# A change to a kernel

A Trainium2 kernel in Tile for eight cores. Each change is traced through the code before it is run; then its result is given, and at the end why.

## The inputs

From the reference program:

~~~python
D_MODEL = 1024
BATCH = 1
SEQ = 1024
DEPTH = 1
GRID_W = 64
HG_HEADS = 4
HG_DK = 128
HG_DV = 128
HG_W = HG_HEADS * HG_DK
HG_CHUNK = 64
AT_HEADS = 8
AT_KV_HEADS = 2
AT_GROUP = AT_HEADS // AT_KV_HEADS
AT_HD = 64
AT_W = AT_HEADS * AT_HD
AT_KV_W = AT_KV_HEADS * AT_HD
Q_BLOCK = 128
ROPE_THETA = 10000.0
ROPE_AXIS_DIM = AT_HD // 2
D_FF = 2816
CONV_W = 3
EPS = 1e-6
IN_SIZES = (HG_W, HG_W, HG_W, HG_W, HG_W,
            AT_W, AT_KV_W, AT_KV_W,
            D_MODEL, D_MODEL)
D_IN = int(sum(IN_SIZES))
IN_SPLITS = tuple(int(v) for v in np.cumsum(IN_SIZES)[:-1])
kernel_name = "hybrid_hgrn2_gqa2drope_convffn_encoder"
_first_inputs = setup_float32
_narrow_inputs = setup_float32
~~~

The reference program's inputs, by name, type and shape, before any split over the cores:

~~~text
x: bfloat16 [1, 1024, 1024]
norm1_g: bfloat16 [1, 1024]
w_in: bfloat16 [1, 1024, 5376]
hg_lb_fwd: bfloat16 [2, 512]
hg_lb_bwd: bfloat16 [2, 512]
hg_onorm_g: bfloat16 [1, 128]
q_norm_g: bfloat16 [1, 64]
k_norm_g: bfloat16 [1, 64]
w_branch_a: bfloat16 [1, 512, 1024]
w_branch_b: bfloat16 [1, 512, 1024]
w_out: bfloat16 [1, 1024, 1024]
norm2_g: bfloat16 [1, 1024]
w_up: bfloat16 [1, 1024, 5632]
conv_w: bfloat16 [1, 3, 5632]
conv_b: bfloat16 [1, 5632]
w_down: bfloat16 [1, 2816, 1024]
~~~

## The kernel

This version passes the check below.

~~~python
from contextlib import ExitStack
import ml_dtypes
import numpy as np
import concourse.bass as bass
from concourse import mybir
BF = mybir.dt.bfloat16
FH = mybir.dt.float16
F32 = mybir.dt.float32
U8 = mybir.dt.uint8
AF = mybir.ActivationFunctionType
OP = mybir.AluOpType
AX = mybir.AxisListType
EPS = 1e-6
GROUPS = [list(range(8))]
def input_shard_spec():
    return {}
def _tables():
    bf = ml_dtypes.bfloat16
    eye = np.eye(128, dtype=np.float32)
    perm = np.stack([eye, eye[::-1]]).astype(bf)
    pos = np.arange(1024)
    inv = 10000.0 ** (-np.arange(0, 32, 2, dtype=np.float32) / 32.0)
    trig = []
    for d in range(2):
        t = pos if d == 0 else 1023 - pos
        cols = []
        for p in (t // 64, t % 64):
            ang = p.astype(np.float32)[:, None] * inv[None, :]
            cols.append((np.cos(ang), np.sin(ang)))
        cos = np.concatenate([cols[0][0], cols[0][0], cols[1][0], cols[1][0]], axis=1)
        sin = np.concatenate([-cols[0][1], cols[0][1], -cols[1][1], cols[1][1]], axis=1)
        cs = np.stack([cos, sin], axis=1)
        trig.append(cs.reshape(8, 128, 128).transpose(1, 0, 2).reshape(128, 1024))
    trig = np.stack(trig).astype(np.float16)
    hm = np.ones((8, 130), np.float32)
    hm[0, 0] = 0
    hm[7, 129] = 0
    core = np.concatenate([hm, (np.arange(8) % 2)[:, None].astype(np.float32)], axis=1).astype(bf)
    p = np.arange(128)
    amask = ((p[:, None] <= p[None, :]) & (p[:, None] // 64 == p[None, :] // 64)).astype(np.uint8)
    return perm, trig, core, amask
def kernel(tc, ins, outs):
    nc = tc.nc
    out = outs[0]
    pid = nc.partition_id()
    dirv = pid % 2
    head = pid // 2
    kvh = pid // 4
    perm_np, trig_np, core_np, amask_np = _tables()
    perm_d = nc.inline_tensor(perm_np, "c_perm")
    trig_d = nc.inline_tensor(trig_np, "c_trig")
    core_d = nc.inline_tensor(core_np, "c_core")
    amask_d = nc.inline_tensor(amask_np, "c_amask")
    x = ins["x"][0]
    w_in = ins["w_in"][0]
    w_up = ins["w_up"][0]
    w_down = ins["w_down"][0]
    V, S, G, T, Y = nc.vector, nc.scalar, nc.gpsimd, nc.tensor, nc.sync
    with ExitStack() as es:
        P = es.enter_context(tc.sbuf_pool(name="P", bufs=1))
        W = es.enter_context(tc.sbuf_pool(name="W", bufs=10))
        esP = ExitStack()
        PS = esP.enter_context(tc.psum_pool(name="PS", bufs=1))
        NB = {"s1": 2, "s2": 2, "pv": 1, "b1": 2, "gx": 1}
        def bank(shape, name="pb", tag="b1"):
            return PS.tile(shape, F32, name=name, tag=tag, bufs=NB[tag])
        esA = ExitStack()
        A = esA.enter_context(tc.sbuf_pool(name="A", bufs=1))
        esX = ExitStack()
        X = esX.enter_context(tc.sbuf_pool(name="X", bufs=1))
        perm = P.tile([128, 128], BF, name="perm")
        ident = P.tile([128, 128], BF, name="ident")
        S.dma_start(out=perm[:], in_=perm_d[bass.ds(dirv, 1), :, :].rearrange("a p f -> p (a f)"))
        S.dma_start(out=ident[:], in_=perm_d[0])
        nident = P.tile([128, 128], BF, name="nident")
        xt = [X.tile([128, 1024], BF, name="xt%d" % i) for i in range(8)]
        win = X.tile([128, 8, 576], BF, name="win")
        def xload(i):
            Y.dma_start(out=xt[i][:], in_=x[bass.ds((dirv * (7 - 2 * i) + i) * 128, 128), :])
        def wcols(dst0, off, n):
            Y.dma_start(out=win[:, :, dst0:dst0 + n],
                        in_=w_in[:, bass.ds(off, n)].rearrange("(k p) c -> p k c", p=128))
        for i in range(4):
            xload(i)
        wcols(256, 2560 + pid * 64, 64)
        wcols(320, 3072 + kvh * 64, 64)
        wcols(384, 512 + head * 128, 128)
        wcols(512, 3200 + kvh * 64, 64)
        for i in range(4, 8):
            xload(i)
        wcols(0, 1024 + dirv * 512 + head * 128, 128)
        xo = X.tile([128, 1024], BF, name="xo")
        xh = X.tile([2, 1024], BF, name="xh")
        Y.dma_start(out=xo[:], in_=x[bass.ds(pid * 128, 128), :])
        Y.dma_start(out=xh[0:1, :], in_=x[bass.ds((pid * 128 + 1023) % 1024, 1), :])
        Y.dma_start(out=xh[1:2, :], in_=x[bass.ds((pid * 128 + 128) % 1024, 1), :])
        wcols(128, head * 128, 128)
        vrow = P.tile([128, 3, 128], BF, name="vrow")
        V.memset(vrow[0:32, 0, :], 0.0)
        epsc = P.tile([128, 1], F32, name="epsc")
        V.memset(epsc[:], EPS)
        S.dma_start(out=vrow[0:8, 0, :], in_=ins["norm1_g"][0].rearrange("(r f) -> r f", f=128))
        S.preload_act_table_set("natural_log_exp_and_others")
        G.dma_start(out=vrow[16:18, 0, :], in_=ins["hg_lb_fwd"][:, bass.ds(head * 128, 128)])
        G.dma_start(out=vrow[18:20, 0, :], in_=ins["hg_lb_bwd"][:, bass.ds(head * 128, 128)])
        G.dma_start(out=vrow[20:21, 0, :], in_=ins["hg_onorm_g"][:, :])
        G.dma_start(out=vrow[8:16, 0, :], in_=ins["norm2_g"][0].rearrange("(r f) -> r f", f=128))
        gqk = P.tile([128, 2, 64], BF, name="gqk")
        G.dma_start(out=gqk[:, 0, :], in_=ins["q_norm_g"][0:1, :].to_broadcast([128, 64]))
        G.dma_start(out=gqk[:, 1, :], in_=ins["k_norm_g"][0:1, :].to_broadcast([128, 64]))
        trig = A.tile([128, 8, 2, 64], FH, name="trig")
        G.dma_start(out=trig[:], in_=trig_d[bass.ds(dirv, 1), :, :].rearrange("a p (t c d) -> p (a t) c d", t=8, c=2))
        corec = P.tile([128, 131], BF, name="corec")
        G.dma_start(out=corec[:], in_=core_d[bass.ds(pid, 1), :].to_broadcast([128, 131]))
        amask = P.tile([128, 128], U8, name="amask")
        G.dma_start(out=amask[:], in_=amask_d[:, :])
        G.dma_start(out=vrow[0:44, 1, :], in_=ins["conv_w"][0, 0].rearrange("(r f) -> r f", f=128))
        G.dma_start(out=vrow[44:88, 1, :], in_=ins["conv_w"][0, 1].rearrange("(r f) -> r f", f=128))
        G.dma_start(out=vrow[0:44, 2, :], in_=ins["conv_w"][0, 2].rearrange("(r f) -> r f", f=128))
        G.dma_start(out=vrow[44:88, 2, :], in_=ins["conv_b"][0].rearrange("(r f) -> r f", f=128))
        def wtile():
            return W.tile([128, 4096], BF, name="wt", tag="wt")
        gp = []
        for i in range(5):
            t = wtile()
            tv = t[:].rearrange("p (k c) -> p k c", k=8)
            c0 = (2048, 4352, 4864, 3328, 3840)[i]
            Y.dma_start(out=tv, in_=w_in[:, c0:c0 + 512].rearrange("(k p) c -> p k c", p=128))
            gp.append(tv)
        wa = wtile()[:].rearrange("p (k c) -> p k c", k=4)
        Y.dma_start(out=wa, in_=ins["w_branch_a"][0].rearrange("(k p) c -> p k c", p=128))
        wb = []
        wbv = ins["w_branch_b"][0].rearrange("(j o p) c -> o p j c", o=2, p=64)
        for o in range(2):
            t = wtile()[:].rearrange("p (k c) -> p k c", k=4)
            Y.dma_start(out=t[0:64], in_=wbv[o])
            wb.append(t)
        wo = []
        for o in range(2):
            t = wtile()[:].rearrange("p (k c) -> p k c", k=4)
            Y.dma_start(out=t, in_=ins["w_out"][0][o * 512:(o + 1) * 512, :].rearrange("(k p) c -> p k c", p=128))
            wo.append(t)
        wu, wd = [None] * 11, [None] * 6
        def load_up(i, t):
            t = t.rearrange("p (k g c) -> p k g c", k=8, g=2)
            for g in range(2):
                c0 = g * 2816 + i * 256
                Y.dma_start(out=t[:, :, g, :], in_=w_up[:, c0:c0 + 256].rearrange("(k p) c -> p k c", p=128))
            wu[i] = t
        def load_down(i, t):
            n = 4 if i < 5 else 2
            t = t.rearrange("p (k c) -> p k c", k=4)
            Y.dma_start(out=t[:, 0:n], in_=w_down[i * 512:i * 512 + n * 128, :].rearrange("(k p) c -> p k c", p=128))
            wd[i] = t
        ffn_order = []
        for i in range(6):
            ffn_order += [(load_up, 2 * i)] + ([(load_up, 2 * i + 1)] if i < 5 else []) + [(load_down, i)]
        onesm = P.tile([128, 128], BF, name="onesm")
        G.memset(onesm[:], 1.0 / 1024)
        onesh = P.tile([128, 128], BF, name="onesh")
        G.memset(onesh[:], 1.0 / 128)
        rmask = A.tile([128, 1024], BF, name="rmask")
        G.memset(rmask[:], 1.0)
        G.memset(rmask[:].rearrange("p (n c) -> p n c", c=64)[:, :, 0:1], 0.0)
        def rsqrt(dst, src, scale=1.0):
            S.activation(dst, src, AF.Ln, scale=scale, bias=epsc[:])
            S.activation(dst, dst, AF.Exp, scale=-0.5)
        uT = P.tile([128, 8, 1024], FH, name="uT", tag="uT")
        stat = A.tile([128, 16], F32, name="stat")
        permr = A.tile([128, 8, 128], FH, name="permr")
        vec = P.tile([128, 24], F32, name="vec")
        g1c, g2c, onc = vec[:, 0:8], vec[:, 8:16], vec[:, 20:21]
        corf = P.tile([128, 131], F32, name="corf")
        hmask, dflag = corf[:, 0:130], corf[:, 130:131]
        lbd = P.tile([128, 8], F32, name="lbd")
        lb, omlb, nomlb = lbd[:, 4:5], lbd[:, 5:6], lbd[:, 6:7]
        sg = A.tile([128, 1024], F32, name="sg")
        qh = A.tile([128, 1024], BF, name="qh")
        tok = A.tile([128, 8, 384], FH, name="tok")
        G.memset(tok[:, :, 320:384], 1.0)
        def sq_act(i):
            jk = A.tile([128, 1024], BF, name="jka", tag="ep")
            S.activation(jk[:], xt[i][:], AF.Square, accum_out=stat[:, i:i + 1])
        def sq_dve(i):
            jk = A.tile([128, 1024], BF, name="jkv", tag="en")
            V.scalar_tensor_tensor(out=jk[:], in0=xt[i][:], scalar=1.0, in1=xt[i][:],
                                   op0=OP.mult, op1=OP.mult, accum_out=stat[:, i:i + 1])
        def rs(i, n):
            rsqrt(stat[:, 8 + i:8 + i + n], stat[:, i:i + n], 1.0 / 1024)
            for ii in range(i, i + n):
                V.tensor_scalar(out=permr[:, ii, :], in0=perm[:], scalar1=stat[:, 8 + ii:9 + ii], scalar2=None, op0=OP.mult)
        def tr(hf):
            for k in range(8):
                pt = bank([128, 512], "tps", "s1" if k % 2 else "s2")
                for q in range(4):
                    T.matmul(pt[:, q * 128:(q + 1) * 128], lhsT=xt[hf * 4 + q][:, k * 128:(k + 1) * 128],
                             rhs=permr[:, hf * 4 + q, :], start=True, stop=True)
                dst = uT[:, k, hf * 512:(hf + 1) * 512]
                if k % 2 == 0:
                    S.activation(dst, pt[:], AF.Copy, scale=g1c[:, k:k + 1])
                else:
                    V.tensor_scalar(out=dst, in0=pt[:], scalar1=g1c[:, k:k + 1], scalar2=None, op0=OP.mult)
        def tokproj(i):
            pp = bank([128, 320], "pp")
            for k in range(8):
                T.matmul(pp[:], lhsT=uT[:, k, i * 128:(i + 1) * 128], rhs=win[:, k, 256:576], start=(k == 0), stop=(k == 7))
            S.activation(tok[:, i, 0:320], pp[:], AF.Copy)
        def proj(hf, w0, tag):
            pf = bank([128, 512], "pf", tag)
            for k in range(8):
                T.matmul(pf[:], lhsT=win[:, k, w0:w0 + 128], rhs=uT[:, k, hf * 512:(hf + 1) * 512],
                         start=(k == 0), stop=(k == 7))
            return pf
        with tc.manual_schedule(engines={mybir.EngineType.Activation, mybir.EngineType.DVE, mybir.EngineType.PE}):
            sq_act(0)
            sq_dve(1)
            sq_act(2)
            vps = bank([128, 32], "vps", "gx")
            T.matmul(vps[:, 0:32], lhsT=vrow[0:32, 0, :], rhs=ident[0:32, 0:32], start=True, stop=True)
            sq_dve(3)
            V.tensor_copy(out=vec[:], in_=vps[:, 0:24])
            rs(0, 4)
            tr(0)
            sq_act(4)
            sq_dve(5)
            tokproj(0)
            tokproj(1)
            sq_act(6)
            sq_dve(7)
            rs(4, 4)
            tokproj(2)
            V.tensor_copy(out=corf[:], in_=corec[:])
            V.tensor_sub(out=lbd[:, 0:1], in0=vec[:, 16:17], in1=vec[:, 17:18])
            V.tensor_sub(out=lbd[:, 1:2], in0=vec[:, 18:19], in1=vec[:, 19:20])
            V.tensor_sub(out=lbd[:, 2:3], in0=lbd[:, 1:2], in1=lbd[:, 0:1])
            V.scalar_tensor_tensor(out=lbd[:, 4:5], in0=lbd[:, 2:3], scalar=dflag, in1=lbd[:, 0:1], op0=OP.mult, op1=OP.add)
            V.tensor_scalar(out=lbd[:, 5:6], in0=lbd[:, 4:5], scalar1=-1.0, scalar2=None, op0=OP.mult)
            tr(1)
            tokproj(3)
        def sigmoid_exp(dst, src, tmp, scale=-1.0):
            S.activation(tmp, src, AF.Exp, scale=scale)
            S.activation(tmp, tmp, AF.Ln, bias=1.0)
            S.activation(dst, tmp, AF.Exp, scale=-1.0)
        sigmoid_exp(lbd[:, 4:6], lbd[:, 4:6], lbd[:, 0:2])
        V.tensor_scalar(out=lbd[:, 6:7], in0=lbd[:, 5:6], scalar1=-1.0, scalar2=None, op0=OP.mult)
        gl = A.tile([128, 1024], F32, name="gl", tag="gl")
        for hf in range(2):
            sl = slice(hf * 512, (hf + 1) * 512)
            pf = proj(hf, 0, "gx" if hf else "pv")
            sigmoid_exp(sg[:, sl], pf[:], gl[:, sl])
        xT = P.tile([128, 8, 130], BF, name="xT")
        for q in range(4):
            pt = bank([128, 2, 128], "xtp", "gx")
            for j in range(2):
                k = q * 2 + j
                T.matmul(pt[:, j, :], lhsT=xo[:, k * 128:(k + 1) * 128], rhs=ident[:], start=True, stop=True)
            V.tensor_copy(out=xT[:, q * 2:q * 2 + 2, 1:129], in_=pt[:])
        pt = bank([128, 8, 2], "xhp", "gx")
        for k in range(8):
            T.matmul(pt[:, k, :], lhsT=xh[0:2, k * 128:(k + 1) * 128], rhs=ident[0:2, 0:2], start=True, stop=True)
        V.tensor_copy(out=xT[:, :, 0:130:129], in_=pt[:])
        uO = P.tile([128, 8, 130], FH, name="uO")
        sqo = X.tile([128, 8, 130], BF, name="sqo")
        G.tensor_tensor(out=sqo[:], in0=xT[:], in1=xT[:], op=OP.mult)
        G.tensor_tensor(out=uO[:], in0=xT[:], in1=g1c.unsqueeze(2).to_broadcast([128, 8, 130]), op=OP.mult)
        ps = bank([128, 130], "rpso", "gx")
        for k in range(8):
            T.matmul(ps[:], lhsT=onesm[:], rhs=sqo[:, k, :], start=(k == 0), stop=(k == 7))
        ro = X.tile([128, 130], FH, name="ro")
        rof = X.tile([128, 130], F32, name="rof")
        S.activation(rof[:], ps[:], AF.Ln, bias=epsc[:])
        S.activation(ro[:], rof[:], AF.Exp, scale=-0.5)
        V.tensor_tensor(out=uO[:], in0=uO[:], in1=ro[:].unsqueeze(1).to_broadcast([128, 8, 130]), op=OP.mult)
        for i in range(4, 8):
            tokproj(i)
        pqs = [proj(0, 128, "pv"), proj(1, 128, "s1")]
        vps = bank([128, 176], "vps2", "gx")
        T.matmul(vps[:, 0:88], lhsT=vrow[0:88, 1, :], rhs=ident[0:88, 0:88], start=True, stop=True)
        T.matmul(vps[:, 88:176], lhsT=vrow[0:88, 2, :], rhs=ident[0:88, 0:88], start=True, stop=True)
        cvec = P.tile([128, 176], F32, name="cvec")
        S.activation(cvec[:], vps[:], AF.Copy)
        cwc = [cvec[:, 0:44], cvec[:, 44:88], cvec[:, 88:132]]
        cbc = cvec[:, 132:176]
        cg = A.tile([128, 8, 2, 64], FH, name="cg")
        sgn = A.tile([128, 8, 2, 64], FH, name="sgn")
        for c in range(2):
            G.tensor_tensor(out=cg[:, :, c, :], in0=trig[:, :, 0, :],
                            in1=gqk[:, c:c + 1, :].to_broadcast([128, 8, 64]), op=OP.mult)
            for ax in range(2):
                for hh in range(2):
                    d0 = ax * 32 + hh * 16
                    s0 = ax * 32 + (1 - hh) * 16
                    G.tensor_tensor(out=sgn[:, :, c, d0:d0 + 16], in0=trig[:, :, 1, d0:d0 + 16],
                                    in1=gqk[:, c:c + 1, s0:s0 + 16].to_broadcast([128, 8, 16]), op=OP.mult)
        G.tensor_scalar(out=nident[:], in0=ident[:], scalar1=-1.0, scalar2=None, op0=OP.mult)
        qT = A.tile([65, 1024], FH, name="qT")
        kT = A.tile([65, 1024], FH, name="kT")
        G.memset(kT[64:65, :], 1.0)
        for hf in range(2):
            ts = slice(hf * 4, hf * 4 + 4)
            qk = tok[:, ts, 0:128]
            qsq = A.tile([128, 4, 128], BF, name="qsq", tag="qsq", bufs=2)
            V.tensor_tensor(out=qsq[:], in0=qk, in1=qk, op=OP.mult)
            qms = A.tile([128, 8], F32, name="qms", tag="qms", bufs=2)
            V.tensor_reduce(out=qms[:], in_=qsq[:].rearrange("p t (c d) -> p (t c) d", d=64), axis=AX.X, op=OP.add)
            rsqrt(qms[:], qms[:], 1.0 / 64)
            qm2 = qms[:].rearrange("p (t c) -> p t c", c=2)
            V.tensor_scalar(out=qm2[:, :, 0:1], in0=qm2[:, :, 0:1], scalar1=0.125, scalar2=None, op0=OP.mult)
            qn = A.tile([128, 4, 128], FH, name="qn", tag="qn", bufs=2)
            V.tensor_tensor(out=qn[:].rearrange("p t (c d) -> p t c d", d=64),
                            in0=qk.rearrange("p t (c d) -> p t c d", d=64),
                            in1=qm2.unsqueeze(3).to_broadcast([128, 4, 2, 64]), op=OP.mult)
            r1 = A.tile([128, 4, 128], FH, name="r1", tag="r1", bufs=2)
            V.tensor_tensor(out=r1[:], in0=qn[:], in1=cg[:, ts].rearrange("p t c d -> p t (c d)"), op=OP.mult)
            r2 = A.tile([128, 4, 128], FH, name="r2", tag="qsq", bufs=2)
            qn5 = qn[:].rearrange("p t (x h d) -> p (t x) h d", h=2, d=16)
            r25 = r2[:].rearrange("p t (x h d) -> p (t x) h d", h=2, d=16)
            sg5 = sgn[:, ts].rearrange("p t c (x h d) -> p (t c x) h d", h=2, d=16)
            for hh in range(2):
                V.tensor_tensor(out=r25[:, :, hh, :], in0=qn5[:, :, 1 - hh, :], in1=sg5[:, :, hh, :], op=OP.mult)
            qr = A.tile([128, 4, 128], FH, name="qr", tag="qn", bufs=2)
            V.tensor_tensor(out=qr[:], in0=r1[:], in1=r2[:], op=OP.add)
            for c, dstt in ((1, kT), (0, qT)):
                pt = bank([64, 512], "qkp", "s1" if c else "s2")
                for j in range(4):
                    T.matmul(pt[:, j * 128:(j + 1) * 128], lhsT=qr[:, j, c * 64:(c + 1) * 64], rhs=ident[:],
                             start=True, stop=True)
                S.activation(dstt[0:64, hf * 512:(hf + 1) * 512], pt[:], AF.Copy)
        S.activation(gl[:], sg[:], AF.Ln, scale=omlb, bias=lb)
        kk = A.tile([128, 1024], BF, name="kk")
        G.tensor_scalar(out=kk[:], in0=sg[:], scalar1=nomlb, scalar2=omlb, op0=OP.mult, op1=OP.add)
        bc = A.tile([128, 1024], F32, name="bc")
        V.tensor_tensor_scan(out=bc[:], data0=rmask[:], data1=gl[:], initial=0.0, op0=OP.mult, op1=OP.add)
        b3 = bc[:].rearrange("p (n c) -> p n c", c=64)
        bm = A.tile([128, 16, 64], F32, name="bm", tag="gl")
        V.tensor_tensor(out=bm[:], in0=b3, in1=b3[:, :, 31:32].to_broadcast([128, 16, 64]), op=OP.subtract)
        al = A.tile([128, 16], F32, name="al")
        V.tensor_tensor(out=al[:, 0:15].unsqueeze(2), in0=bm[:, 0:15, 63:64], in1=b3[:, 1:16, 31:32], op=OP.add)
        S.activation(al[:, 0:15], al[:, 0:15], AF.Exp)
        ep = A.tile([128, 1024], BF, name="ep", tag="ep")
        en = A.tile([128, 1024], BF, name="en", tag="en")
        bmf = bm[:].rearrange("p n c -> p (n c)")
        S.activation(en[:], bmf, AF.Exp, scale=-1.0)
        kd = A.tile([128, 1024], BF, name="kd")
        V.tensor_tensor(out=kd[:], in0=kk[:], in1=en[:], op=OP.mult)
        for hf in range(2):
            sl = slice(hf * 512, (hf + 1) * 512)
            sq_ = A.tile([128, 512], F32, name="sq_", tag="ep" if hf else "sq_")
            sigmoid_exp(sq_[:], pqs[hf][:], sq_[:])
            V.tensor_tensor(out=qh[:, sl], in0=pqs[hf][:], in1=sq_[:], op=OP.mult)
        S.activation(ep[:], bmf, AF.Exp)
        qd = A.tile([128, 1024], BF, name="qd")
        G.tensor_tensor(out=qd[:], in0=qh[:], in1=ep[:], op=OP.mult)
        esX.close()
        PT = esA.enter_context(tc.sbuf_pool(name="PT", bufs=1))
        graw = P.tile([128, 20, 130], BF, name="graw")
        gsig = P.tile([128, 20, 130], BF, name="gsig")
        og = P.tile([128, 4, 130], BF, name="og")
        SIG0 = 7
        def gate_units():
            n = 0
            for i in range(5):
                for c2 in range(2):
                    pg = bank([128, 2, 130], "pg", "gx" if n % 2 == 0 or 4 <= n < SIG0 else "pv")
                    for j in range(2):
                        c = c2 * 2 + j
                        for k in range(8):
                            T.matmul(pg[:, j, :], lhsT=gp[i][:, k, c * 128:(c + 1) * 128], rhs=uO[:, k, :],
                                     start=(k == 0), stop=(k == 7))
                    g0 = (0, 12, 16, 4, 8)[i] + c2 * 2
                    if n < SIG0:
                        S.activation(graw[:, g0:g0 + 2, :], pg[:], AF.Copy)
                    else:
                        S.activation(gsig[:, g0:g0 + 2, :], pg[:], AF.Sigmoid)
                    n += 1
                    yield
        units = gate_units()
        def fill():
            next(units, None)
        nmx = PT.tile([128, 2, 8], F32, name="nmx")
        nmb = PT.tile([128, 8], FH, name="nmb")
        aT = PT.tile([64, 1026], BF, name="aT")
        G.memset(aT[:, 0:1026:1025], 0.0)
        rden = PT.tile([64, 1024], F32, name="rden")
        def smax(i, hf):
            ps = bank([128, 512], "smax", "s1")
            T.matmul(ps[:], lhsT=qT[0:64, i * 128:(i + 1) * 128],
                     rhs=kT[0:64, hf * 512:(hf + 1) * 512], start=True, stop=True)
            V.tensor_reduce(out=nmx[:, hf, i:i + 1], in_=ps[:], axis=AX.X, op=OP.max)
        def putmax(hq):
            ts = slice(hq * 4, hq * 4 + 4)
            V.tensor_tensor(out=nmb[:, ts], in0=nmx[:, 0, ts], in1=nmx[:, 1, ts], op=OP.max)
            pm = bank([128, 512], "pm", "s2")
            for j in range(4):
                i = hq * 4 + j
                T.matmul(pm[64:65, j * 128:(j + 1) * 128], lhsT=nmb[:, i:i + 1], rhs=nident[:], start=True, stop=True)
            S.activation(qT[64:65, hq * 512:(hq + 1) * 512], pm[64:65, :], AF.Copy)
        def sexp(hq, kt):
            ps = bank([128, 512], "sexp", "s2")
            T.matmul(ps[:], lhsT=kT[:, kt * 128:(kt + 1) * 128], rhs=qT[:, hq * 512:(hq + 1) * 512], start=True, stop=True)
            pe = PT.tile([128, 512], FH, name="pe", tag="pe", bufs=6)
            S.activation(pe[:], ps[:], AF.Exp)
            return pe
        def pvmm(pv, kt, pe):
            T.matmul(pv[:], lhsT=tok[:, kt, 256:384], rhs=pe[:], start=(kt == 0), stop=(kt == 7))
        def attdiv(hq, pv):
            sl = slice(hq * 512, (hq + 1) * 512)
            S.activation(rden[:, sl], pv[64:128, :], AF.Ln)
            e = S.activation(rden[:, sl], rden[:, sl], AF.Exp, scale=-1.0)
            V.tensor_tensor(out=aT[:, 1 + hq * 512:1 + (hq + 1) * 512], in0=pv[0:64, :], in1=rden[:, sl], op=OP.mult)
            return e.ins
        kdT = PT.tile([128, 8, 128], BF, name="kdT")
        asb = PT.tile([128, 8, 128], BF, name="asb")
        tn = PT.tile([128, 16, 128], BF, name="tn")
        oT = PT.tile([128, 1026], BF, name="oT")
        G.memset(asb[:], 0.0)
        G.memset(oT[:, 0:1026:1025], 0.0)
        def kdt(q):
            pt = bank([128, 4, 128], "kdp")
            for j in range(4):
                i = q * 4 + j
                T.matmul(pt[:, j, :], lhsT=kd[:, i * 128:(i + 1) * 128], rhs=ident[:], start=True, stop=True)
            S.activation(kdT[:, q * 4:q * 4 + 4, :], pt[:], AF.Copy)
        def intra(q):
            pa = bank([128, 4, 128], "pa")
            for j in range(4):
                sl = slice((q * 4 + j) * 128, (q * 4 + j + 1) * 128)
                T.matmul(pa[:, j, :], lhsT=kd[:, sl], rhs=qd[:, sl], start=True, stop=True)
            V.copy_predicated(out=asb[:, q * 4:q * 4 + 4, :], mask=amask[:].unsqueeze(1).to_broadcast([128, 4, 128]), data=pa[:])
        pu = {}
        def umm(q):
            for o in range(2):
                pu[q, o] = bank([128, 4, 128], "pu%d" % o)
            for j in range(8):
                n = q * 8 + j
                if n < 15:
                    hp = (n % 2) * 64
                    T.matmul(pu[q, n % 2][:, j // 2, :], lhsT=kdT[hp:hp + 64, n // 2, :], rhs=tok[hp:hp + 64, n // 2, 128:256],
                             start=True, stop=True)
        wsts = []
        def state(n):
            wst = PT.tile([128, 128], F32, name="wst", tag="wst", bufs=5)
            src = pu[n // 8, n % 2][:, (n % 8) // 2, :]
            if n == 0:
                V.tensor_copy(out=wst[:], in_=src)
            else:
                V.scalar_tensor_tensor(out=wst[:], in0=wsts[-1][:], scalar=al[:, n - 1:n], in1=src,
                                       op0=OP.mult, op1=OP.add)
            if n % 2:
                G.tensor_scalar(out=tn[:, n + 1, :], in0=wst[:], scalar1=al[:, n:n + 1], scalar2=None, op0=OP.mult)
            else:
                S.activation(tn[:, n + 1, :], wst[:], AF.Copy, scale=al[:, n:n + 1])
            wsts.append(wst)
        def omm(hf):
            po = bank([128, 512], "po")
            for j in range(4):
                i = hf * 4 + j
                T.matmul(po[:, j * 128:(j + 1) * 128], lhsT=tok[:, i, 128:256], rhs=asb[:, i, :],
                         start=(j == 0), stop=False, skip_group_check=True)
            for j in range(8):
                n = hf * 8 + j
                if n:
                    T.matmul(po[:, j * 64:(j + 1) * 64], lhsT=tn[:, n, :], rhs=qd[:, n * 64:(n + 1) * 64],
                             start=False, stop=(j == 7), skip_group_check=True)
            S.activation(oT[:, 1 + hf * 512:1 + (hf + 1) * 512], po[:], AF.Copy)
        snd = P.tile([128, 8, 130], BF, name="snd")
        recv = P.tile([128, 8, 130], BF, name="recv")
        sndb = P.tile([64, 8, 130], BF, name="sndb")
        recvb = P.tile([64, 8, 130], BF, name="recvb")
        def put(sn, src, i, eng):
            slot = dirv * (7 - 2 * i) + i
            eng.tensor_copy(out=sn[:, bass.ds(slot, 1), :], in_=src[:, i * 128:i * 128 + 130].unsqueeze(1))
        with tc.manual_schedule(engines={mybir.EngineType.PE, mybir.EngineType.DVE}):
            kdt(0)
            kdt(1)
            fill()
            fill()
            for i in range(4):
                smax(i, 0)
                smax(i, 1)
                if i < 3:
                    fill()
            putmax(0)
            intra(0)
            intra(1)
            umm(0)
            pv = bank([128, 512], "pv0", "pv")
            pes = []
            for kt in range(8):
                pes.append(sexp(0, kt))
                smax(4 + kt // 2, kt % 2)
                if kt:
                    pvmm(pv, kt - 1, pes[kt - 1])
                if kt >= 4:
                    state(kt - 4)
            putmax(1)
            for n in range(4, 8):
                state(n)
            pvmm(pv, 7, pes[7])
            umm(1)
            attdiv(0, pv)
            for n in range(8, 15):
                state(n)
            for i in range(3):
                put(sndb, aT, i, V)
            pv = bank([128, 512], "pv1", "pv")
            pes = []
            for kt in range(8):
                pes.append(sexp(1, kt))
                if kt:
                    pvmm(pv, kt - 1, pes[kt - 1])
                if kt in (2, 4):
                    fill()
            omm(0)
            pvmm(pv, 7, pes[7])
            omm(1)
            last_exp = attdiv(1, pv)
            for i in range(3, 8):
                put(sndb, aT, i, V)
        for i in range(8):
            put(snd, oT, i, G)
        for sn, rc in ((snd, recv), (sndb, recvb)):
            with tc.collective(replica_groups=GROUPS, shared_outs=[rc[:]], sems=1) as cc:
                (rsem,) = cc.sems
                inc = cc.remote_dma_broadcast_einops(rc[:], sn[:], remote_sem=rsem, rearrange="R p S f -> S p R f")
                cc.wait_inc(rsem, inc, acquire=[rc[:]])
        with tc.issue_after(last_exp), tc.manual_schedule(engines={mybir.EngineType.Activation}):
            S.activation(gsig[:, 0:6, :], graw[:, 0:6, :], AF.Sigmoid)
            S.activation(gsig[:, 12:20, :], graw[:, 12:20, :], AF.Sigmoid)
            for _ in units:
                pass
            S.preload_act_table_set("natural_log_exp_and_others")
        esA.close()
        esP.close()
        PS = es.enter_context(tc.psum_pool(name="PB", bufs=1))
        NB = {"b1": 5, "gx": 1, "pd": 2}
        ut2 = P.tile([128, 2, 4096], BF, name="ut2", tag="uT")
        W2 = es.enter_context(tc.sbuf_pool(name="W2", bufs=5))
        gate_dma = P.tile([64, 8], BF, name="gate_dma")
        with tc.manual_schedule(engines={mybir.EngineType.SP}):
            for i, (ld, a) in enumerate(ffn_order):
                if i == 6:
                    Y.dma_start(out=gate_dma[:], in_=recvb[:, :, 0])
                if i < 2:
                    ld(a, ut2[:, i, :])
                elif 7 <= i < 12:
                    ld(a, W2.tile([128, 4096], BF, name="wt2", tag="wt2")[:])
                else:
                    ld(a, wtile()[:])
        B = es.enter_context(tc.sbuf_pool(name="B", bufs=1))
        with tc.manual_schedule(engines={mybir.EngineType.Activation}):
            oh = B.tile([128, 4, 130], BF, name="oh")
            rv = recv[:].rearrange("p (h d) f -> p h d f", d=2)
            V.tensor_tensor(out=oh[:], in0=rv[:, :, 0, 0:130], in1=rv[:, :, 1, 129::-1], op=OP.add)
            V.scalar_tensor_tensor(out=og[:], in0=graw[:, 0:4, :], scalar=onc, in1=gsig[:, 0:4, :], op0=OP.mult, op1=OP.mult)
            sga, sgb = gsig[:, 4:12, :], gsig[:, 12:20, :]
            osq = B.tile([128, 4, 130], BF, name="osq")
            S.activation(osq[:], oh[:], AF.Square)
            ors = B.tile([128, 4, 130], F32, name="ors")
            oa = B.tile([128, 4, 130], BF, name="oa")
            for q in range(2):
                ps = bank([128, 2, 130], "ops")
                T.matmul(ps[:], lhsT=onesh[:], rhs=osq[:, q * 2:q * 2 + 2, :], start=True, stop=True)
                rsqrt(ors[:, q * 2:q * 2 + 2, :], ps[:])
            ohg = B.tile([128, 4, 130], BF, name="ohg")
            V.tensor_tensor(out=ohg[:], in0=oh[:], in1=og[:], op=OP.mult)
            V.tensor_tensor(out=oa[:], in0=ohg[:], in1=ors[:], op=OP.mult)
            mT = B.tile([128, 8, 130], BF, name="mT")
            tbs = []
            for c2 in range(4):
                pb_ = bank([128, 2, 130], "yb")
                for j in range(2):
                    c = c2 * 2 + j
                    for s in range(8):
                        rhs = recvb[:, s, :] if s % 2 == 0 else recvb[:, s, 129::-1]
                        T.matmul(pb_[:, j, :], lhsT=wb[s % 2][0:64, s // 2, c * 128:(c + 1) * 128], rhs=rhs,
                                 start=(s == 0), stop=(s == 7))
                tb = B.tile([128, 2, 130], F32, name="tb", tag="tb", bufs=4)
                V.tensor_tensor(out=tb[:], in0=pb_[:], in1=sgb[:, c2 * 2:c2 * 2 + 2, :], op=OP.mult)
                tbs.append(tb)
            for c2 in range(4):
                pa_ = bank([128, 2, 130], "ya")
                for j in range(2):
                    c = c2 * 2 + j
                    for k in range(4):
                        T.matmul(pa_[:, j, :], lhsT=wa[:, k, c * 128:(c + 1) * 128], rhs=oa[:, k, :],
                                 start=(k == 0), stop=(k == 3))
                ta = B.tile([128, 2, 130], F32, name="ta", tag="ta", bufs=2)
                V.tensor_tensor(out=ta[:], in0=pa_[:], in1=sga[:, c2 * 2:c2 * 2 + 2, :], op=OP.mult)
                V.tensor_tensor(out=mT[:, c2 * 2:c2 * 2 + 2, :], in0=ta[:], in1=tbs[c2][:], op=OP.add)
            x2 = B.tile([128, 8, 130], F32, name="x2")
            x2b = B.tile([128, 8, 128], BF, name="x2b")
            hn = B.tile([128, 8, 130], FH, name="hn")
            sq2 = B.tile([128, 8, 130], BF, name="sq2")
            rp = bank([128, 130], "rp", "gx")
            for c2 in range(4):
                ps = bank([128, 2, 130], "wo")
                for j in range(2):
                    c = c2 * 2 + j
                    for k in range(8):
                        T.matmul(ps[:, j, :], lhsT=wo[k // 4][:, k % 4, c * 128:(c + 1) * 128], rhs=mT[:, k, :],
                                 start=(k == 0), stop=(k == 7))
                cs = slice(c2 * 2, c2 * 2 + 2)
                V.tensor_tensor(out=x2[:, cs, :], in0=ps[:], in1=xT[:, cs, :], op=OP.add)
                S.activation(sq2[:, cs, :], x2[:, cs, :], AF.Square)
                G.tensor_tensor(out=hn[:, cs, :], in0=x2[:, cs, :], in1=g2c[:, cs].unsqueeze(2).to_broadcast([128, 2, 130]), op=OP.mult)
                G.tensor_copy(out=x2b[:, cs, :], in_=x2[:, cs, 1:129])
            for k in range(8):
                T.matmul(rp[:], lhsT=onesm[:], rhs=sq2[:, k, :], start=(k == 0), stop=(k == 7))
            rf = B.tile([128, 130], F32, name="rf")
            rsqrt(rf[:], rp[:])
            rh = B.tile([128, 130], FH, name="rh")
            V.tensor_tensor(out=rh[:], in0=rf[:], in1=hmask, op=OP.mult)
            for q in range(2):
                V.tensor_tensor(out=hn[:, q * 4:q * 4 + 4, :], in0=hn[:, q * 4:q * 4 + 4, :],
                                in1=rh[:].unsqueeze(1).to_broadcast([128, 4, 130]), op=OP.mult)
            S.preload_act_table_set("silu_and_others")
        hh_ = B.tile([128, 22, 128], BF, name="hh")
        def down(j, hf):
            T.matmul(pd[hf][:], lhsT=hh_[:, j, :], rhs=wd[j // 4][:, j % 4, hf * 512:(hf + 1) * 512],
                     start=False, stop=(j == 21), skip_group_check=True)
        pd = [bank([128, 512], "pd%d" % hf, "pd") for hf in range(2)]
        for hf in range(2):
            for c in range(4):
                T.matmul(pd[hf][:, c * 128:(c + 1) * 128], lhsT=x2b[:, hf * 4 + c, :], rhs=ident[:],
                         start=(c == 0), stop=False, skip_group_check=True)
        for j in range(22):
            ps = bank([128, 2, 130], "up")
            for g in range(2):
                for k in range(8):
                    T.matmul(ps[:, g, :], lhsT=wu[j // 2][:, k, g, (j % 2) * 128:(j % 2) * 128 + 128], rhs=hn[:, k, :],
                             start=(k == 0), stop=(k == 7))
            cv = []
            for g in range(2):
                ct = g * 22 + j
                c0 = B.tile([128, 128], F32, name="c0", tag="c0", bufs=4)
                S.activation(c0[:], ps[:, g, 0:128], AF.Identity, scale=cwc[0][:, ct:ct + 1], bias=cbc[:, ct:ct + 1])
                c1 = B.tile([128, 128], F32, name="c1", tag="c1", bufs=4)
                V.scalar_tensor_tensor(out=c1[:], in0=ps[:, g, 1:129], scalar=cwc[1][:, ct:ct + 1], in1=c0[:],
                                       op0=OP.mult, op1=OP.add)
                c2 = B.tile([128, 128], F32, name="c2", tag="c2", bufs=4)
                V.scalar_tensor_tensor(out=c2[:], in0=ps[:, g, 2:130], scalar=cwc[2][:, ct:ct + 1], in1=c1[:],
                                       op0=OP.mult, op1=OP.add)
                cv.append(c2)
            sl_ = B.tile([128, 128], F32, name="sl_", tag="sl_", bufs=3)
            S.activation(sl_[:], cv[1][:], AF.Silu)
            G.tensor_tensor(out=hh_[:, j, :], in0=cv[0][:], in1=sl_[:], op=OP.mult)
            down(j, 0)
        osb = B.tile([128, 2, 512], BF, name="osb")
        everyt = P.tile([128, 2, 8, 512], BF, name="every", tag="uT")
        everyh = [everyt[:, hf] for hf in range(2)]
        outv = out[0].rearrange("(r p) f -> p r f", p=128)
        for hf in range(2):
            if hf == 1:
                for j in range(22):
                    down(j, 1)
            if hf == 0:
                S.activation(osb[:, 0, :], pd[0][:], AF.Copy)
            else:
                V.tensor_copy(out=osb[:, 1, :], in_=pd[1][:])
            eh = everyh[hf]
            with tc.collective(replica_groups=GROUPS, shared_outs=[eh], sems=1) as cc:
                (rs,) = cc.sems
                inc = cc.remote_dma_broadcast_einops(eh, osb[:, hf, :], remote_sem=rs, repeat="R p f -> S p R f")
                cc.wait_inc(rs, inc, acquire=[eh])
            Y.dma_start(out=outv[:, :, hf * 512:(hf + 1) * 512], in_=eh)
~~~

## The check

Each version is built for the chip and then run in the instruction-level simulator with its race detector on. The run must end, and the outputs must be finite and agree with the reference within bounds. A version can fail by a data race, a semaphore race, a deadlock, NaN or inf, wrong values, a read of memory that it has not written, or a refusal by the build. The simulator fills memory that was never written with NaN and refuses most reads of bytes that still belong to an earlier tile. Tile gives a tile its slot at its first write; tiles of one tag take their slots in the order in which the code first writes them, while other ready work may be reordered; a deadlock over slots is found when the kernel is built.

## Change 1, to the kernel above

~~~diff
--- before.py
+++ after.py
@@ -129,12 +129,8 @@
             gp.append(tv)
         wa = wtile()[:].rearrange("p (k c) -> p k c", k=4)
         Y.dma_start(out=wa, in_=ins["w_branch_a"][0].rearrange("(k p) c -> p k c", p=128))
-        wb = []
-        wbv = ins["w_branch_b"][0].rearrange("(j o p) c -> o p j c", o=2, p=64)
-        for o in range(2):
-            t = wtile()[:].rearrange("p (k c) -> p k c", k=4)
-            Y.dma_start(out=t[0:64], in_=wbv[o])
-            wb.append(t)
+        wb = wtile()[:].rearrange("p (k c) -> p k c", k=4)
+        Y.dma_start(out=wb, in_=ins["w_branch_b"][0].rearrange("(k p) c -> p k c", p=128))
         wo = []
         for o in range(2):
             t = wtile()[:].rearrange("p (k c) -> p k c", k=4)
@@ -293,8 +289,10 @@
                     G.tensor_tensor(out=sgn[:, :, c, d0:d0 + 16], in0=trig[:, :, 1, d0:d0 + 16],
                                     in1=gqk[:, c:c + 1, s0:s0 + 16].to_broadcast([128, 8, 16]), op=OP.mult)
         G.tensor_scalar(out=nident[:], in0=ident[:], scalar1=-1.0, scalar2=None, op0=OP.mult)
-        qT = A.tile([65, 1024], FH, name="qT")
-        kT = A.tile([65, 1024], FH, name="kT")
+        qT = A.tile([128, 1024], FH, name="qT")
+        kT = A.tile([128, 1024], FH, name="kT")
+        G.memset(qT[64:128, :], 0.0)
+        G.memset(kT[64:128, :], 0.0)
         G.memset(kT[64:65, :], 1.0)
         for hf in range(2):
             ts = slice(hf * 4, hf * 4 + 4)
@@ -384,8 +382,8 @@
         rden = PT.tile([64, 1024], F32, name="rden")
         def smax(i, hf):
             ps = bank([128, 512], "smax", "s1")
-            T.matmul(ps[:], lhsT=qT[0:64, i * 128:(i + 1) * 128],
-                     rhs=kT[0:64, hf * 512:(hf + 1) * 512], start=True, stop=True)
+            T.matmul(ps[:], lhsT=qT[:, i * 128:(i + 1) * 128],
+                     rhs=kT[:, hf * 512:(hf + 1) * 512], start=True, stop=True)
             V.tensor_reduce(out=nmx[:, hf, i:i + 1], in_=ps[:], axis=AX.X, op=OP.max)
         def putmax(hq):
             ts = slice(hq * 4, hq * 4 + 4)
@@ -481,6 +479,7 @@
                 if i < 3:
                     fill()
             putmax(0)
+            fill()
             intra(0)
             intra(1)
             umm(0)
@@ -539,11 +538,11 @@
         gate_dma = P.tile([64, 8], BF, name="gate_dma")
         with tc.manual_schedule(engines={mybir.EngineType.SP}):
             for i, (ld, a) in enumerate(ffn_order):
-                if i == 6:
+                if i == 7:
                     Y.dma_start(out=gate_dma[:], in_=recvb[:, :, 0])
                 if i < 2:
                     ld(a, ut2[:, i, :])
-                elif 7 <= i < 12:
+                elif 8 <= i < 13:
                     ld(a, W2.tile([128, 4096], BF, name="wt2", tag="wt2")[:])
                 else:
                     ld(a, wtile()[:])
@@ -566,15 +565,18 @@
             V.tensor_tensor(out=ohg[:], in0=oh[:], in1=og[:], op=OP.mult)
             V.tensor_tensor(out=oa[:], in0=ohg[:], in1=ors[:], op=OP.mult)
             mT = B.tile([128, 8, 130], BF, name="mT")
+            rb = B.tile([128, 4, 130], BF, name="rb")
+            rbv = recvb[:].rearrange("p (h d) f -> p h d f", d=2)
+            S.activation(rb[0:64, :, :], rbv[:, :, 0, :], AF.Copy)
+            V.tensor_copy(out=rb[64:128, :, :], in_=rbv[:, :, 1, 129::-1])
             tbs = []
             for c2 in range(4):
                 pb_ = bank([128, 2, 130], "yb")
                 for j in range(2):
                     c = c2 * 2 + j
-                    for s in range(8):
-                        rhs = recvb[:, s, :] if s % 2 == 0 else recvb[:, s, 129::-1]
-                        T.matmul(pb_[:, j, :], lhsT=wb[s % 2][0:64, s // 2, c * 128:(c + 1) * 128], rhs=rhs,
-                                 start=(s == 0), stop=(s == 7))
+                    for k in range(4):
+                        T.matmul(pb_[:, j, :], lhsT=wb[:, k, c * 128:(c + 1) * 128], rhs=rb[:, k, :],
+                                 start=(k == 0), stop=(k == 3))
                 tb = B.tile([128, 2, 130], F32, name="tb", tag="tb", bufs=4)
                 V.tensor_tensor(out=tb[:], in0=pb_[:], in1=sgb[:, c2 * 2:c2 * 2 + 2, :], op=OP.mult)
                 tbs.append(tb)
~~~

### Trace

1. Hunks in order.
 - `wb`: two half-height `wt` tiles become one full-height tile, so 9 tiles precede the FFN loads in the 10-slot tag.
 - `qT`, `kT`: 65 to 128 partitions, with two new memsets on rows 64–127.
 - `smax`: contracts over 128 rows instead of 64.
 - A new `fill()` after `putmax(0)`: one more gate unit is drawn inside the PE/DVE manual block. It touches PSUM tags `gx`/`pv` and ScalarE.
 - FFN loads: the gate DMA moves from i=6 to i=7, and the `W2` range becomes 8..12.
 - `rb`: a new B tile [128,4,130], filled by ScalarE and VectorE. The branch-b matmuls run 4 trips with K=128.

2. Does the `wb` row order agree? The old view `(j o p)` with o=2, p=64 puts weight row j*128+o*64+p in `wb[o][p, j]`. The new view `(k p)` puts row k*128+p in `wb[p, k]`, so partitions 0–63 are o=0 and 64–127 are o=1. `rb[0:64, k]` takes slot 2k, and `rb[64:128, k]` takes slot 2k+1 reversed by `129::-1`. The old loop paired slot s with `wb[s % 2]` at `s // 2`. For k=0: slots 0 and 1; for k=3: slots 6 and 7. The sums are equal.

3. Are the extra rows of `qT` and `kT` written before they are read? `G.memset(qT[64:128, :], 0.0)` and its `kT` twin cover rows 64–127, then `kT[64:65]` becomes 1.0. Rows 0–63 are written by `S.activation(dstt[0:64, ...])` for both halves. Everything `smax` and `sexp` read has a writer.

4. Does row 64 disturb `smax`? It adds `qT[64]` times 1. `smax(0..3)` reads columns 0–511 before `putmax(0)` writes row 64 there, so the term is 0. `smax(4..7)`, run at kt=0..7, reads columns 512–1023, which `putmax(1)` writes only after that loop. The term is 0 again; rows 65–127 are zero times zero. In `sexp` row 64 carries the negated maximum as before.

5. The added `fill()`: which units are drawn, and on which banks? The tag is `"gx" if n % 2 == 0 or 4 <= n < SIG0 else "pv"` with `SIG0 = 7`.
 - The first two fills: n=0 `gx`, n=1 `pv`.
 - In the i loop, i=0,1,2: n=2 `gx`, n=3 `pv`, n=4 `gx`.
 - New fill after `putmax(0)`: n=5, and 4<=5<7, so `gx`.
 - Second attention loop, `if kt in (2, 4)`: kt=2 draws n=6 (`gx`); kt=4 draws n=7.
 For n=7, 7%2=1 and 4<=7<7 is false, so it takes `pv`. Formerly the same places drew n=5 and n=6, both `gx`, and n=7..9 ran after the block.

6. Is a `pv` slot free at kt=4? `NB` gives `"pv": 1`. `pv = bank([128, 512], "pv1", "pv")` is made before the loop and first written by `pvmm(pv, 0, pes[0])` at kt=1, once `attdiv(0, pv)` has released pv0. At kt=2 and kt=3 it accumulates again. At kt=4 the order is `sexp(1,4)`, `pvmm(pv, 3, ...)`, then `fill()`: n=7's first matmul must give its `pg` tile the only `pv` slot while pv1 holds it.

7. Can pv1 be released while that matmul waits? Its release needs all its accessors: `pvmm` 4..7 and the reads in `attdiv(1, pv)`. `pvmm(pv, 4, ...)` is issued on PE at kt=5, and `pvmm(pv, 7, ...)` after `omm(0)`. The block is `tc.manual_schedule(engines={mybir.EngineType.PE, mybir.EngineType.DVE})`, so PE keeps the code's order and these stand behind n=7's matmul. The cycle is: n=7 matmul waits for the pv1 release; the release waits for `pvmm` 4..7 and `attdiv(1)`; those matmuls wait behind n=7 on PE. Tile's slot allocation sees this at build time.

8. Could another order open the cycle? Giving n=7 the slot before pv1 would contradict first-write order within the tag, since pv1 is first written at kt=1 and n=7 at kt=4. Postponing n=7 would break the manual PE order. The name `pv` in `pvmm` still denotes pv1, so no accessor has gone. Neither escape is available.

9. The sigmoid at n=7 would also bring `AF.Sigmoid` into the middle of the exponentials. The Trainium skill's ScalarE page says the back end places the needed table load, so that alone costs time. The later sigmoid of `graw` rows 0–5 and 12–19 covers g0 of n=0..6 (0, 2, 12, 14, 16, 18, 4), and n=7 writes `gsig` 6:8 directly. Values would agree if it ran.

10. FFN slots: i=2 takes the tenth `wt` slot, i=3..6 take four gate slots, and i=7 takes the fifth after the gate DMA; i=13..16 take `wa`, `wb` and two `wo`. `W2` gets exactly 5 tiles. The gate waits for `recvb`, which needs none of these loads, so no cycle arises here.

11. Space: with 32-byte padding, P is 44,512 bytes, W 81,920, W2 40,960 and B with `rb` 42,336. The sum is 209,728 against about 212,800. P+W+A+X sums to 212,480, and wider `qT`/`kT` add no bytes per partition.

12. `rb` operands: ScalarE copies partitions 0–63 in place, and VectorE shifts 0–63 to 64–127, one SBUF input starting on a quadrant. `recvb` is acquired by `cc.wait_inc`, so it is written first. Both halves of `rb` precede the matmuls as tracked dependencies.

13. The one fault found is certain on every schedule: n=7 asks for the single `pv` slot while pv1 is mid-accumulation on the in-order PE stream. The build is expected to report a slot deadlock before simulation. The merged branch-b contraction and zero-padded attention rows appear sound.

Verdict before the run: it deadlocks (chance of passing: 3 in 100).

### Result

The version deadlocked.

~~~text
concourse.bass_interp.DeadlockException: Deadlock detected!
Tile pg_994 (needed by I-995, InstMatmult from kernel.py::366) is waiting for a slot of tag 'pv' of pool 'PS' (bufs=1); all of that tag's slots are held by pv1_951.
Tile wt_1150 (needed by I-1151, InstDMACopy from kernel.py::144) is waiting for a slot of tag 'wt' (without tag= or offset=, a tile's tag is its name) of pool 'W' (bufs=10); all of that tag's slots are held by wt_1140, wt_1142, wt_1145, wt_1148, wt_178, wt_180, wt_182, wt_184, wt_186, wt_188.
If the tiles on a line above must be live at the same time, raise bufs= for their tag or give some of them another tag.
Core 0, ins I-996, InstMatmult from kernel.py::366 deadlocked waiting for instruction I-995, InstMatmult from kernel.py::366 to start in instruction I-996
Core 0, ins I-997, InstMatmult from kernel.py::366 deadlocked waiting for instruction I-996, InstMatmult from kernel.py::366 to start in instruction I-997
Core 0, ins I-1004, InstMatmult from kernel.py::366 deadlocked waiting for instruction I-1002, InstMatmult from concourse/ke
~~~

## Trying a fix

Steps 5 to 7 found it: pg_994 is unit n=7's tile, needed by I-995, and pv1_951 holds the only `pv` slot. The line on wt_1150 follows: FFN load i=6 needs `gp[3]`, which n=7 still reads. Unit 7 must take `gx` and defer its sigmoid.

~~~diff
--- before.py
+++ after.py
@@ -355,5 +355,5 @@
         gsig = P.tile([128, 20, 130], BF, name="gsig")
         og = P.tile([128, 4, 130], BF, name="og")
-        SIG0 = 7
+        SIG0 = 8
         def gate_units():
             n = 0
@@ -525,5 +525,5 @@
                 cc.wait_inc(rsem, inc, acquire=[rc[:]])
         with tc.issue_after(last_exp), tc.manual_schedule(engines={mybir.EngineType.Activation}):
-            S.activation(gsig[:, 0:6, :], graw[:, 0:6, :], AF.Sigmoid)
+            S.activation(gsig[:, 0:8, :], graw[:, 0:8, :], AF.Sigmoid)
             S.activation(gsig[:, 12:20, :], graw[:, 12:20, :], AF.Sigmoid)
             for _ in units:
~~~

Unit 7 now waits only for unit 6's copy out of `gx`, which needs nothing later on PE. It writes `graw` 6:8, and the wider sigmoid fills `gsig` 6:8; units 8 and 9 write 8:12 after the block. No buffer grows. The new rounding to bfloat16 matches the other early units. The remaining risk is a fault in the merged branch-b contraction or the zero rows, which the deadlock would have hidden. Chance of passing: 88 in 100.

The patched version passed the check.

The run confirms that the build now orders every slot and the values agree; the patched version was not run on a chip. The patch cures the fault and keeps the extra `fill()`. Unit 7 gives up its direct sigmoid from PSUM and takes turns with unit 6 on `gx`. The tag alone opens the cycle of step 7; the sigmoid is no part of that cycle, so the build did not require deferring it. Dropping 4 from `if kt in (2, 4)` would also serve, but returns the added draw. No run tested the other hunks alone.

## Why change 1 failed

When every slot of a tag is held, the first write of a new tile must not stand on an in-order engine ahead of work that every release needs; here the tag has one slot. The slot rule under the check and the manual schedule on PE give this. Before the change, the block drew n=0 to 6: its `pv` units, n=1 and n=3, came before pv0's first write, and n=7 ran after the block. The build stops while ordering, so no program exists.

The trace in hindsight. The verdict before the run was right. Steps 5 to 7 decided it and hold: the unit count, the single slot, and the matmuls queued on PE. Step 10's count of gate slots also holds, and it makes the message's second line a consequence rather than a second fault. The other hunks stand unaltered in the patched version, which passed with all of them together.

To carry over. When a call is added to a generator that picks its pool tag by position, recount which unit each later call draws, and check that no unit asks for a tag whose slots are all held by tiles with uses still behind it on an engine under manual schedule.
